# Extra PE warm-up matmuls at the ends of the projection and delta-key stages and before the expert combine, and the combine's first row tile loaded in column halves

A Trainium2 kernel in raw Bass, reviewed for correctness before it was run.

## The reference

~~~python
import jax
import jax.numpy as jnp
from jax import lax
import numpy as np
D_MODEL = 1024
BATCH = 1
SEQ = 1024
DEPTH = 2
CHUNK = 64
N_EVEN = (DEPTH + 1) // 2
N_ODD = DEPTH // 2
A_HEADS = 8
A_KV_HEADS = 2
A_HEAD_DIM = 64
A_WINDOW = 128
A_WIN_CHUNKS = A_WINDOW // CHUNK
ROPE_THETA = 10000.0
B_HEADS = 4
B_HEAD_DIM = 128
B_CONV = 4
NORM_EPS = 1e-6
C_WIDTH = D_MODEL
C_HEADS = 4
C_BLOCK = C_WIDTH // C_HEADS
C_CONV = 4
C_EXP = 8.0
N_GROUPS = 4
EXPERTS_PER_GROUP = 8
N_EXPERTS = N_GROUPS * EXPERTS_PER_GROUP
TOP_K_INNER = 2
D_EXPERT = 512
MOE_BLOCK = 128
DN_ALPHA = (2.0 * DEPTH) ** 0.25
DN_BETA = (8.0 * DEPTH) ** -0.25
LN_EPS = 1e-5
A_Q = A_HEADS * A_HEAD_DIM
A_KV = A_KV_HEADS * A_HEAD_DIM
B_W = B_HEADS * B_HEAD_DIM
HYB_IN = A_Q + 2 * A_KV + 4 * B_W + 2 * B_HEADS
HYB_MIX = A_Q + B_W
HYB_SPLITS = [A_Q, A_Q + A_KV, A_Q + 2 * A_KV, A_Q + 2 * A_KV + 3 * B_W,
              A_Q + 2 * A_KV + 4 * B_W, A_Q + 2 * A_KV + 4 * B_W + B_HEADS]
kernel_name = "hybrid_swa_deltanet_rglru_hmoe"
F32 = jnp.float32
def layer_norm(x, g, b):
    xf = x.astype(F32)
    mu = xf.mean(-1, keepdims=True)
    var = jnp.square(xf - mu).mean(-1, keepdims=True)
    return ((xf - mu) * lax.rsqrt(var + LN_EPS) * g.astype(F32) + b.astype(F32)).astype(x.dtype)
def causal_conv(x, w):
    k, c = w.shape
    return lax.conv_general_dilated(x, w[:, None, :].astype(x.dtype), window_strides=(1,),
                                    padding=[(k - 1, 0)], dimension_numbers=('NWC', 'WIO', 'NWC'),
                                    feature_group_count=c)
def rope(x, positions):
    half = x.shape[-1] // 2
    inv = ROPE_THETA ** (-jnp.arange(half, dtype=F32) / half)
    ang = positions.astype(F32)[..., None] * inv
    cos = jnp.cos(ang)[:, :, None, :]
    sin = jnp.sin(ang)[:, :, None, :]
    x1 = x[..., :half].astype(F32)
    x2 = x[..., half:].astype(F32)
    return jnp.concatenate([x1 * cos - x2 * sin, x2 * cos + x1 * sin], -1).astype(x.dtype)
def sliding_window_sink_attention(q, k, v, sinks):
    bn, s_len, h, hd = q.shape
    kv = k.shape[2]
    g = h // kv
    n = s_len // CHUNK
    qc = q.reshape(bn, n, CHUNK, kv, g, hd).astype(F32)
    def band(t):
        tc = t.reshape(bn, n, CHUNK, kv, hd).astype(F32)
        tc = jnp.pad(tc, ((0, 0), (A_WIN_CHUNKS - 1, 0), (0, 0), (0, 0), (0, 0)))
        return jnp.concatenate([tc[:, j:j + n] for j in range(A_WIN_CHUNKS)], axis=2)
    kb = band(k)
    vb = band(v)
    s = jnp.einsum('bnqkgd,bnjkd->bnkgqj', qc, kb) * (hd ** -0.5)
    key_chunk = (jnp.arange(n)[:, None] - (A_WIN_CHUNKS - 1)
                 + (jnp.arange(A_WIN_CHUNKS * CHUNK) // CHUNK)[None, :])
    valid = key_chunk >= 0
    s = jnp.where(valid[None, :, None, None, None, :], s, -jnp.inf)
    sink = sinks.astype(F32).reshape(kv, g)[None, None, :, :, None, None]
    m = jnp.maximum(s.max(-1, keepdims=True), sink)
    p = jnp.exp(s - m)
    denom = p.sum(-1, keepdims=True) + jnp.exp(sink - m)
    o = jnp.einsum('bnkgqj,bnjkd->bnqkgd', p / denom, vb)
    return o.reshape(bn, s_len, h * hd).astype(q.dtype)
def l2norm(x):
    return x * lax.rsqrt(jnp.sum(x * x, -1, keepdims=True) + NORM_EPS)
def gated_delta_rule(q, k, v, g, beta):
    bn, s_len, h, dk = q.shape
    dv = v.shape[-1]
    n = s_len // CHUNK
    def chunks(t):
        return t.reshape(bn, n, CHUNK, h, -1).transpose(0, 1, 3, 2, 4)
    q, k, v = chunks(q), chunks(k), chunks(v)
    g = g.reshape(bn, n, CHUNK, h).transpose(0, 1, 3, 2)
    beta = beta.reshape(bn, n, CHUNK, h).transpose(0, 1, 3, 2)
    g = jnp.cumsum(g, axis=-1)
    tri = jnp.tril(jnp.ones((CHUNK, CHUNK), bool))
    strict = jnp.tril(jnp.ones((CHUNK, CHUNK), bool), -1)
    decay = jnp.exp(jnp.where(tri, g[..., :, None] - g[..., None, :], -jnp.inf))
    k_beta = k * beta[..., None]
    lower = jnp.where(strict, jnp.einsum('bnhid,bnhjd->bnhij', k_beta, k) * decay, 0.0)
    eye = jnp.eye(CHUNK, dtype=F32)
    t_inv = lax.linalg.triangular_solve(eye + lower, jnp.broadcast_to(eye, lower.shape),
                                        left_side=True, lower=True, unit_diagonal=True)
    u = jnp.einsum('bnhij,bnhjd->bnhid', t_inv, v * beta[..., None])
    w = jnp.einsum('bnhij,bnhjd->bnhid', t_inv, k_beta * jnp.exp(g)[..., None])
    attn = jnp.einsum('bnhid,bnhjd->bnhij', q, k) * decay
    q_g = q * jnp.exp(g)[..., None]
    k_g = k * jnp.exp(g[..., -1:] - g)[..., None]
    g_last = jnp.exp(g[..., -1])
    def step(state, xs):
        qg_i, kg_i, u_i, w_i, attn_i, gl_i = xs
        v_new = u_i - jnp.einsum('bhcd,bhde->bhce', w_i, state)
        o = jnp.einsum('bhcd,bhde->bhce', qg_i, state) + jnp.einsum('bhij,bhje->bhie', attn_i, v_new)
        state = state * gl_i[..., None, None] + jnp.einsum('bhcd,bhce->bhde', kg_i, v_new)
        return state, o
    xs = tuple(jnp.moveaxis(t, 1, 0) for t in (q_g, k_g, u, w, attn, g_last))
    state0 = jnp.zeros((bn, h, dk, dv), F32)
    _, o = lax.scan(step, state0, xs)
    return o.transpose(1, 0, 3, 2, 4).reshape(bn, s_len, h, dv)
def hybrid_mixer(x, positions, w_in, sinks, conv_w, a_log, dt_bias, norm_g, w_out):
    bn, s_len, _ = x.shape
    proj = x @ w_in
    aq, ak, av, bqkv, bz, bbeta, ba = jnp.split(proj, HYB_SPLITS, axis=-1)
    q = rope(aq.reshape(bn, s_len, A_HEADS, A_HEAD_DIM), positions)
    k = rope(ak.reshape(bn, s_len, A_KV_HEADS, A_HEAD_DIM), positions)
    v = av.reshape(bn, s_len, A_KV_HEADS, A_HEAD_DIM)
    ya = sliding_window_sink_attention(q, k, v, sinks)
    qkv = jax.nn.silu(causal_conv(bqkv, conv_w).astype(F32))
    bq, bk, bv = jnp.split(qkv, [B_W, 2 * B_W], axis=-1)
    bq = l2norm(bq.reshape(bn, s_len, B_HEADS, B_HEAD_DIM)) * (B_HEAD_DIM ** -0.5)
    bk = l2norm(bk.reshape(bn, s_len, B_HEADS, B_HEAD_DIM))
    bv = bv.reshape(bn, s_len, B_HEADS, B_HEAD_DIM)
    beta = jax.nn.sigmoid(bbeta.astype(F32))
    g = -jnp.exp(a_log.astype(F32)) * jax.nn.softplus(ba.astype(F32) + dt_bias.astype(F32))
    o = gated_delta_rule(bq, bk, bv, g, beta)
    z = bz.reshape(bn, s_len, B_HEADS, B_HEAD_DIM).astype(F32)
    o = o * lax.rsqrt(jnp.mean(o * o, -1, keepdims=True) + NORM_EPS) * norm_g.astype(F32) * jax.nn.silu(z)
    yb = o.reshape(bn, s_len, B_W).astype(x.dtype)
    return jnp.concatenate([ya, yb], axis=-1) @ w_out
def rglru_mixer(x, w_in, conv_w, conv_b, w_a, b_a, w_x, b_x, lam, w_out):
    bn, s_len, _ = x.shape
    proj = x @ w_in
    xg, xr = jnp.split(proj, [C_WIDTH], axis=-1)
    xr = (causal_conv(xr, conv_w) + conv_b).astype(F32)
    xh = xr.reshape(bn, s_len, C_HEADS, C_BLOCK)
    r = jax.nn.sigmoid(jnp.einsum('bshi,hij->bshj', xh, w_a.astype(F32)).reshape(bn, s_len, C_WIDTH) + b_a)
    i = jax.nn.sigmoid(jnp.einsum('bshi,hij->bshj', xh, w_x.astype(F32)).reshape(bn, s_len, C_WIDTH) + b_x)
    log_a = -C_EXP * r * jax.nn.softplus(-lam.astype(F32))
    a = jnp.exp(log_a)
    b = jnp.sqrt(-jnp.expm1(2.0 * log_a)) * (i * xr)
    def combine(left, right):
        al, bl = left
        ar, br = right
        return al * ar, ar * bl + br
    _, h = lax.associative_scan(combine, (a, b), axis=1)
    y = jax.nn.gelu(xg.astype(F32)) * h
    return y.astype(x.dtype) @ w_out
def grouped_expert_ffn(xf, expert_idx, gate, w_gate, w_up, w_down):
    t_len, k_sel = expert_idx.shape
    d = xf.shape[-1]
    n_rows_used = t_len * k_sel
    flat_e = expert_idx.reshape(n_rows_used)
    flat_tok = jnp.arange(n_rows_used, dtype=jnp.int32) // k_sel
    flat_w = gate.reshape(n_rows_used).astype(F32)
    order = jnp.argsort(flat_e)
    se = flat_e[order]
    counts = jnp.bincount(flat_e, length=N_EXPERTS)
    padded = (counts + MOE_BLOCK - 1) // MOE_BLOCK * MOE_BLOCK
    start = jnp.cumsum(counts) - counts
    pad_end = jnp.cumsum(padded)
    pad_start = pad_end - padded
    dest = pad_start[se] + jnp.arange(n_rows_used, dtype=jnp.int32) - start[se]
    n_blocks = n_rows_used // MOE_BLOCK + N_EXPERTS
    n_rows = n_blocks * MOE_BLOCK
    row_tok = jnp.zeros((n_rows,), jnp.int32).at[dest].set(flat_tok[order])
    row_w = jnp.zeros((n_rows,), F32).at[dest].set(flat_w[order])
    block_e = jnp.minimum(jnp.searchsorted(pad_end, jnp.arange(n_blocks) * MOE_BLOCK, side='right'),
                          N_EXPERTS - 1)
    xb = xf[row_tok].reshape(n_blocks, MOE_BLOCK, d)
    def expert_block(args):
        xi, e = args
        hid = jax.nn.silu(xi @ w_gate[e]) * (xi @ w_up[e])
        return hid @ w_down[e]
    yb = lax.map(expert_block, (xb, block_e))
    yw = yb.reshape(n_rows, d).astype(F32) * row_w[:, None]
    return jax.ops.segment_sum(yw, row_tok, num_segments=t_len).astype(xf.dtype)
def hierarchical_moe(x, rg_w, rg_b, re_w, re_b, w_gate, w_up, w_down):
    bn, s_len, d = x.shape
    t_len = bn * s_len
    xf = x.reshape(t_len, d)
    xr = xf.astype(F32)
    tok = jnp.arange(t_len)
    group_logits = xr @ rg_w.astype(F32) + rg_b.astype(F32)
    group_prob = jax.nn.softmax(group_logits, axis=-1)
    g_top = jnp.argmax(group_logits, axis=-1)
    p_top = group_prob[tok, g_top]
    expert_logits = (xr @ re_w.astype(F32) + re_b.astype(F32)).reshape(t_len, N_GROUPS, EXPERTS_PER_GROUP)
    in_group = expert_logits[tok, g_top]
    top_v, top_i = lax.top_k(in_group, TOP_K_INNER)
    expert_idx = g_top[:, None].astype(jnp.int32) * EXPERTS_PER_GROUP + top_i.astype(jnp.int32)
    gate = p_top[:, None] * jax.nn.softmax(top_v, axis=-1)
    y = grouped_expert_ffn(xf, expert_idx, gate, w_gate, w_up, w_down)
    return y.reshape(bn, s_len, d)
def setup_inputs(seed: int = 0) -> dict:
    key = jax.random.key(seed)
    ks = jax.random.split(key, 32)
    def nrm(k, shape, fan_in, scale=1.0):
        return jax.random.normal(k, shape, F32) * (scale * fan_in ** -0.5)
    def small(k, shape, scale=0.01):
        return jax.random.normal(k, shape, F32) * scale
    x = jax.random.normal(ks[0], (BATCH, SEQ, D_MODEL), F32)
    offsets = jax.random.randint(ks[1], (BATCH, 1), 0, 4096, dtype=jnp.int32)
    positions = offsets + jnp.arange(SEQ, dtype=jnp.int32)[None, :]
    dt = jnp.exp(jax.random.uniform(ks[6], (N_EVEN, B_HEADS), F32, np.log(1e-3), np.log(1e-1)))
    u = jax.random.uniform(ks[16], (N_ODD, C_WIDTH), F32, 0.81, 0.998)
    a_base = u ** (1.0 / C_EXP)
    return {
        'x': x,
        'positions': positions,
        'hyb_w_in': nrm(ks[2], (N_EVEN, D_MODEL, HYB_IN), D_MODEL),
        'hyb_sinks': small(ks[3], (N_EVEN, A_HEADS), 0.5),
        'hyb_conv_w': nrm(ks[4], (N_EVEN, B_CONV, 3 * B_W), B_CONV),
        'hyb_a_log': jnp.log(jax.random.uniform(ks[5], (N_EVEN, B_HEADS), F32, 1.0, 16.0)),
        'hyb_dt_bias': dt + jnp.log(-jnp.expm1(-dt)),
        'hyb_norm_g': 1.0 + small(ks[7], (N_EVEN, B_HEAD_DIM), 0.02),
        'hyb_w_out': nrm(ks[8], (N_EVEN, HYB_MIX, D_MODEL), HYB_MIX, DN_BETA),
        'rec_w_in': nrm(ks[9], (N_ODD, D_MODEL, 2 * C_WIDTH), D_MODEL),
        'rec_conv_w': nrm(ks[10], (N_ODD, C_CONV, C_WIDTH), C_CONV),
        'rec_conv_b': small(ks[11], (N_ODD, C_WIDTH)),
        'rec_w_a': nrm(ks[12], (N_ODD, C_HEADS, C_BLOCK, C_BLOCK), C_BLOCK),
        'rec_b_a': small(ks[13], (N_ODD, C_WIDTH)),
        'rec_w_x': nrm(ks[14], (N_ODD, C_HEADS, C_BLOCK, C_BLOCK), C_BLOCK),
        'rec_b_x': small(ks[15], (N_ODD, C_WIDTH)),
        'rec_lambda': jnp.log(a_base) - jnp.log1p(-a_base),
        'rec_w_out': nrm(ks[17], (N_ODD, C_WIDTH, D_MODEL), C_WIDTH, DN_BETA),
        'moe_rg_w': nrm(ks[18], (DEPTH, D_MODEL, N_GROUPS), D_MODEL),
        'moe_rg_b': small(ks[19], (DEPTH, N_GROUPS)),
        'moe_re_w': nrm(ks[20], (DEPTH, D_MODEL, N_EXPERTS), D_MODEL),
        'moe_re_b': small(ks[21], (DEPTH, N_EXPERTS)),
        'moe_w_gate': nrm(ks[22], (DEPTH, N_EXPERTS, D_MODEL, D_EXPERT), D_MODEL),
        'moe_w_up': nrm(ks[23], (DEPTH, N_EXPERTS, D_MODEL, D_EXPERT), D_MODEL),
        'moe_w_down': nrm(ks[24], (DEPTH, N_EXPERTS, D_EXPERT, D_MODEL), D_EXPERT, DN_BETA),
        'ln_g': 1.0 + small(ks[25], (DEPTH, 2, D_MODEL), 0.02),
        'ln_b': small(ks[26], (DEPTH, 2, D_MODEL), 0.02),
    }
def reference(x, positions, hyb_w_in, hyb_sinks, hyb_conv_w, hyb_a_log, hyb_dt_bias, hyb_norm_g,
              hyb_w_out, rec_w_in, rec_conv_w, rec_conv_b, rec_w_a, rec_b_a, rec_w_x, rec_b_x,
              rec_lambda, rec_w_out, moe_rg_w, moe_rg_b, moe_re_w, moe_re_b, moe_w_gate, moe_w_up,
              moe_w_down, ln_g, ln_b):
    h = x
    for layer in range(DEPTH):
        i = layer // 2
        if layer % 2 == 0:
            mix = hybrid_mixer(h, positions, hyb_w_in[i], hyb_sinks[i], hyb_conv_w[i], hyb_a_log[i],
                               hyb_dt_bias[i], hyb_norm_g[i], hyb_w_out[i])
        else:
            mix = rglru_mixer(h, rec_w_in[i], rec_conv_w[i], rec_conv_b[i], rec_w_a[i], rec_b_a[i],
                              rec_w_x[i], rec_b_x[i], rec_lambda[i], rec_w_out[i])
        h = layer_norm(DN_ALPHA * h + mix, ln_g[layer, 0], ln_b[layer, 0])
        ffn = hierarchical_moe(h, moe_rg_w[layer], moe_rg_b[layer], moe_re_w[layer], moe_re_b[layer],
                               moe_w_gate[layer], moe_w_up[layer], moe_w_down[layer])
        h = layer_norm(DN_ALPHA * h + ffn, ln_g[layer, 1], ln_b[layer, 1])
    return h
_drawn_inputs = setup_inputs
def setup_inputs(seed=0):
    import zlib
    import numpy as np
    out = dict(_drawn_inputs(seed))
    spreads = {}
    factors = {'hyb_sinks': 31.003,
     'hyb_a_log': 3.641,
     'hyb_norm_g': 22.929,
     'rec_conv_b': 4.502,
     'rec_b_a': 64.0,
     'rec_b_x': 64.0,
     'moe_rg_b': 20.812,
     'moe_re_b': 21.608}
    for name, (base, spread) in spreads.items():
        noise = np.random.default_rng([zlib.crc32(name.encode()), seed]).standard_normal(out[name].shape)
        drawn = base * np.exp(spread * noise) if base else spread * noise
        out[name] = jnp.asarray(drawn.astype(out[name].dtype))
    for name, factor in factors.items():
        out[name] = (out[name] * factor).astype(out[name].dtype)
    return out
~~~

## The kernel before

This version passed the check below.

Parts that the change does not touch are left out, as marked.

~~~python
from contextlib import ExitStack
import numpy as np
import concourse.bass as bass
from concourse import mybir
from concourse.alu_op_type import AluOpType as ALU
ACT = mybir.ActivationFunctionType
F32 = mybir.dt.float32
F32R = mybir.dt.float32r
I32 = mybir.dt.int32
AX = mybir.AxisListType.X
P = 128
SEQ = 1024
D = 1024
NT = SEQ // P
KC = D // P
HALF = 512
A_HEADS, A_KV, A_HD = 8, 2, 64
B_HEADS = 4
CONV = 4
THETA = 10000.0
NORM_EPS, LN_EPS = 1e-6, 1e-5
ALPHA = 4.0 ** 0.25
GROUPS, PER_GROUP = 4, 8
EXPERTS = GROUPS * PER_GROUP
ROUTES = GROUPS + EXPERTS
F = 512
FC = F // P
OVERFLOW = 16
BLOCKS = EXPERTS + OVERFLOW
TABLE = BLOCKS + 2
NOBODY = 1 << 20
PIECE = 2048
RAW, EARLY, SPLIT = 6, 3, 4
ORDER = [("r", 0), ("q", 0), ("r", 1), ("q", 1), ("r", 2), ("q", 2), ("r", 3), ("r", 4), ("q", 3),
         ("k", 0), ("v", 0), ("k", 1), ("v", 1), ("k", 2), ("v", 2), ("k", 3), ("v", 3)]
N_CH = len(ORDER)
KIND = [kind for kind, _ in ORDER]
LAST_ROTARY = max(n for n in range(N_CH) if KIND[n] == "r")
def ahead(n, kinds):
    return sum(kind in kinds for kind in KIND[:n])
C_ID, C_UTRI, C_USTRICT, C_ONES = 0, P, 2 * P, 3 * P
C_AMASK = 4 * P
C_IOTA = C_AMASK + P
C_INV = C_IOTA + P
C_TOKEN = C_INV + 1
C_STEP = C_TOKEN + 2 * NT
C_DOWN = C_STEP + 8
N_CONST = C_DOWN + EXPERTS
R_SINK, R_ALOG, R_DT, R_NORM = 0, 8, 12, 16
R_ROUTE = 16 + P
N_ROW = R_ROUTE + 2 * ROUTES
def constants():
# ... lines 53 to 59 left out
    c[:, C_AMASK:C_AMASK + P] = np.where((i < P // 2) & (j < P // 2), -1e30, 0.0)
    half = A_HD // 2
    c[:, C_IOTA:C_IOTA + P] = j
    inv = np.float32(THETA) ** (-np.arange(half, dtype=np.float32) / np.float32(half))
    c[:, C_INV] = np.where(p % A_HD < half, -1.0, 1.0) * inv[p % half]
    for t in range(2 * NT):
        c[:, C_TOKEN + t] = t * P + p + 1
# ... lines 67 to 76 left out
def program(nc, a, out):
    ctx = ExitStack()
    with ctx:
        def sb(name, shape, dt=F32, scope=ctx):
            return scope.enter_context(nc.sbuf_tensor(name, shape, dt))
# ... lines 82 to 86 left out
        def sem(name):
            stage_sems.append(nc.alloc_semaphore(name))
# ... lines 89 to 93 left out
        h_dram = nc.dram_tensor("h_rows", (SEQ, D), F32, kind="Internal").ap()
        y_dram = nc.dram_tensor("expert_rows", (2 * SEQ, D), F32, kind="Internal").ap()
        ps = ctx.enter_context(nc.psum_tensor("ps", [P, 8, HALF], F32))
# ... lines 97 to 148 left out
def hybrid(m, w_out):
    nc, a, sb, sem = m.nc, m.a, m.sb, m.sem
    at_dram = nc.dram_tensor("key_products", (NT, B_HEADS, P // SUB, SUB, SUB), F32, kind="Internal").ap()
    bt_dram = nc.dram_tensor("beta_rows", (NT * B_HEADS, P), F32, kind="Internal").ap()
    t_dram = nc.dram_tensor("inverses", (2, NT, B_HEADS, P // SUB, SUB, SUB), F32, kind="Internal").ap()
# ... lines 154 to 177 left out
def project(m, qT, kT, v_tok, z, bkq, bkq_r, vb, vb_r, beta, g_raw):
    nc, a, sb, sem, ps, hT = m.nc, m.a, m.sb, m.sem, m.ps, m.hT
    scope = ExitStack()
    with scope:
# ... lines 182 to 193 left out
        LATER = LAST_ROTARY + 4
# ... lines 195 to 217 left out
        PI = float(np.float32(3.1415925))
        with nc.Block() as block:
# ... lines 220 to 235 left out
                    for b in range(4):
                        to, of = SUB * b, SUB * (b ^ 1)
                        sp.dma_start(sq[to:to + SUB, n % 2, :], raw[of:of + SUB, n % 2, CONV - 1:]).then_inc(s_rot[n % 2], 16)
                for n in range(N_CH):
                    if n >= 2:
                        sp.wait_ge(proj, 2 * NT + n - 1)
                    sp.dma_start(w_ch[:, n % 2], a["w_ch"][n]).then_inc(s_w[n % 2], 16)
                    if n >= 2 and KIND[n - 2] == "r":
                        turn_halves(n - 2)
            @block.tensor
            def _(pe):
                pe.wait_ge(s_wv, 16)
                for g in range(2 * NT):
                    t = g % NT
                    cols = slice(t * P, (t + 1) * P)
                    if t % 2 == 0:
                        if g < NT:
                            pe.wait_ge(s_x[t // 2], 16)
                        else:
                            pe.wait_ge(x_split, t + 2)
                    if g >= 4:
                        pe.wait_ge(evac, g - 3)
                    for c in range(KC):
                        if g == NT:
                            pe.wait_ge(z_split, c + 1)
                        if g < NT:
                            mm = pe.matmul(ps[:, g % 4, 0:P + 8], hT[:, c, cols], w_vs[:, c, :], start=(c == 0), stop=(c == KC - 1))
                        else:
                            mm = three(pe, ps[:, g % 4, :], (x_hi[c][:, cols], x_lo[:, c, cols]),
                                       (w_z_hi[:, c, :], w_z_lo[:, c, :]), c == 0, c == KC - 1)
                    mm.then_inc(proj, 1)
                def main(n):
                    pe.wait_ge(w_split, n + 1)
                    pe.wait_ge(evac, 2 * NT if n < 2 else 2 * NT + n - 1)
                    for c in range(KC):
                        for u in range(2):
                            cols = slice(u * HALF, (u + 1) * HALF)
                            mm = three(pe, ps[:, 2 * (n % 2) + u, :], (w_hi(n)[:, c, :], w_lo[:, n % 2, c, :]),
                                       (x_hi[c][:, cols], x_lo[:, c, cols]), c == 0, c == KC - 1)
                    mm.then_inc(proj, 1)
                def after(n):
                    if KIND[n] in "qk":
                        if ahead(n, "qk") == 0:
                            pe.wait_ge(s_in, 64)
                            pe.wait_ge(ones_out, 1)
                        pe.wait_ge(sq_split, ahead(n, "qk") + 1)
                    else:
                        pe.wait_ge(silu, ahead(n, "qkv") + 1)
                    if n >= 2:
                        pe.wait_ge(fin, n - 1)
                    b = 4 + 2 * (n % 2)
                    if KIND[n] in "qk":
                        for u in range(2):
                            cols = slice(u * HALF, (u + 1) * HALF)
                            pe.matmul(ps[:, b + u, :], ones[:], sq_hi[:, cols], start=True, stop=False)
                            mm = pe.matmul(ps[:, b + u, :], ones[:], sq_lo[:, n % 2, cols], start=False, stop=True)
                    else:
                        for t in range(NT):
                            mm = pe.transpose(ps[:, b + t // 4, (t % 4) * P:(t % 4 + 1) * P],
                                              sq[:, n % 2, t * P:(t + 1) * P], m.c(C_ID))
                    mm.then_inc(post, 1)
                for n in range(N_CH):
                    main(n)
                    if n and KIND[n - 1] != "r":
                        after(n - 1)
                after(N_CH - 1)
            @block.scalar
            def _(act):
                steps = Steps(act, s_act)
                def take_w(n):
                    act.wait_ge(s_w[n % 2], 16 * (n // 2 + 1))
                    if n >= LATER:
                        act.wait_ge(fin, LAST_ROTARY + 1)
                    act.activation(w_hi(n), w_ch[:, n % 2], ACT.Copy).then_inc(w_taken, 1)
                for g in range(2 * NT):
                    t = g % NT
                    if g < NT and g % 2 == 0:
                        q = g // 2
                        cols = slice(2 * q * P, 2 * (q + 1) * P)
                        act.wait_ge(s_x[q], 16)
                        for chunks, high in x_hi_parts:
                            act.activation(high[:, :, cols], hT[:, chunks, cols], ACT.Copy).then_inc(x_taken, 1)
                    if g == NT - 2:
                        for c in range(KC):
                            act.wait_ge(s_wz[c // 4], 16)
                            act.activation(w_z_hi[:, c, :], w_z[:, c, :], ACT.Copy).then_inc(z_taken, 1)
                    if g == NT:
                        take_w(0)
                        take_w(1)
                    act.wait_ge(proj, g + 1)
                    if g < NT:
                        steps.link(act.activation(v_tok[:, t, :], ps[:, g % 4, 0:P], ACT.Copy))
                        act.activation(small[:, t, :], ps[:, g % 4, P:P + 8], ACT.Copy).then_inc(evac, 1)
                    else:
                        act.activation(z[:, t, :], ps[:, g % 4, :], ACT.Silu).then_inc(evac, 1)
                act.wait_ge(ang, 1)
                act.activation(sin, sin, ACT.Sin).then_inc(trig, 1)
                act.activation(cos, cos, ACT.Sin).then_inc(trig, 1)
                act.wait_ge(evac, NT)
                act.activation(beta[:], small[:, :, 0:4], ACT.Sigmoid).then_inc(soft_out, 1)
                act.wait_ge(soft_in, 1)
                act.activation(soft[:, 1, :], soft[:, 1, :], ACT.Exp, scale=-1.0).then_inc(soft_out, 1)
                act.wait_ge(s_in, 64)
                act.activation(soft[:, 5, 0:4], m.rows[:, R_ALOG:R_ALOG + 4], ACT.Exp).then_inc(soft_out, 1)
                act.activation(ones[:], m.c(C_ONES), ACT.Copy).then_inc(ones_out, 1)
                act.wait_ge(zero, 1)
                def root(n):
                    act.wait_ge(post, ahead(n, "qkv") + 1)
                    act.wait_ge(fin, n)
                    act.activation(tmp.rearrange("p (u f) -> p u f", u=2), ps[:, 4 + 2 * (n % 2):6 + 2 * (n % 2), :],
                                   ACT.Sqrt, bias=eps[:, 0:1]).then_inc(rooted, 1)
                for n in range(N_CH):
                    act.wait_ge(proj, 2 * NT + n + 1)
                    if n >= 2 and KIND[n - 2] == "r":
                        act.wait_ge(fin, n - 1)
                    elif n >= 2:
                        act.wait_ge(conv, ahead(n - 2, "qkv") + 1)
                    act.activation(raw[:, n % 2, CONV - 1:].rearrange("p (u f) -> p u f", u=2),
                                   ps[:, 2 * (n % 2):2 * (n % 2) + 2, :], ACT.Copy).then_inc(evac, 1)
                    if n and KIND[n - 1] in "qk":
                        root(n - 1)
                    if n + 2 < N_CH:
                        take_w(n + 2)
                    kind, i = ORDER[n]
                    if kind != "r":
                        act.wait_ge(conv, ahead(n, "qkv") + 1)
                        if kind != "v":
                            kq = int(kind == "q")
                            steps.link(act.activation(bkq[:, kq, i, :], acc, ACT.Silu))
                            act.activation(sq[:, n % 2, :], bkq[:, kq, i, :], ACT.Square).then_inc(silu, 1)
                            act.wait_ge(silu, ahead(n, "qkv") + 1)
                            summed = [b for b in range(n) if KIND[b] in "qk"]
                            if summed:
# ... lines 369 to 472 left out
def attention(m, qT, kT, v_tok, inverse, joins):
    nc, sb, sem, ps, hT = m.nc, m.sb, m.sem, m.ps, m.hT
    scope = ExitStack()
    C = P // 2
    with scope:
# ... lines 478 to 488 left out
        with nc.Block() as block:
# ... lines 490 to 509 left out
            def _(pe):
                def scores(t):
                    if t >= 2:
                        pe.wait_ge(expd, t - 1)
                    for i in range(4):
                        for g in range(A_KV):
                            b = 64 * g
                            for half in range(2):
                                q = slice(t * P + C * half, t * P + C * (half + 1))
                                out = ps[C * half:C * (half + 1), 2 * (t % 2) + g, i * P:(i + 1) * P]
                                if t == 0 and half == 0:
                                    for part in range(2):
                                        pe.matmul(out[:, C * part:C * (part + 1)], qT[b:b + 64, i, q], kT[b:b + 64, 0:C],
                                                  start=True, stop=True)
                                else:
                                    first = t * P - C + C * half
                                    mm = pe.matmul(out, qT[b:b + 64, i, q], kT[b:b + 64, first:first + P], start=True, stop=True)
                    mm.then_inc(scored, 1)
# ... lines 528 to 544 left out
                def values(t):
# ... lines 546 to 552 left out
                    for g in range(A_KV):
                        for half, v in enumerate((v_back, v_tok)):
                            for odd in range(2):
                                q = slice(C * half, C * (half + 1))
                                mm = pe.matmul(out[C * odd:C * (odd + 1), 2 * g:2 * g + 2, q], v[:, t, 64 * g:64 * g + 64],
                                               pT[:, t % 2, 4 * g + odd:4 * g + 4:2, q], start=True, stop=True)
# ... lines 559 to 622 left out
                def copy_share(t):
                    act.wait_ge(spread, t + 1)
                    if t >= 2:
                        act.wait_ge(y_done, t - 1)
                    act.activation(share[:, t % 2, :], ps[:, 7, :], ACT.Copy).then_inc(share_out, 1)
                for t in range(NT + 1):
                    if t == NT - 1:
                        inverse.turn(act)
                    if t < NT:
                        exps(t)
                    if t:
                        copy_p(t - 1)
                        copy_share(t - 1)
SUB = 32
def delta_keys(m, bkq, kbg, kg, attnT, beta, g_raw, Gc, glast, at_dram, bt_dram, s_sys, joins, inverse):
    nc, sb, sem, ps = m.nc, m.sb, m.sem, m.ps
    scope = ExitStack()
    H = B_HEADS
    with scope:
        decay = sb("dk_decay", [P, 2, H, P], scope=scope)
        expg = sb("dk_expg", [P, 2, H, P], scope=scope)
        kgs = sb("dk_kgs", [P, 2, H], scope=scope)
        ends = sb("dk_ends", [P, 2, H], scope=scope)
        bg = sb("dk_bg", [P, NT, H], scope=scope)
        bT = sb("dk_beta_t", [NT * H, P], scope=scope)
        summed, gc_out, bg_exp, bg_out, b_turned, bt_out = (sem(f"dk_{x}") for x in
            ("summed", "gc", "bg_exp", "bg", "b_turned", "bt"))
        gb, relu, gexp, diff, expd, masked, qg_out = (sem(f"dk_{x}") for x in
            ("gb", "relu", "gexp", "diff", "exp", "mask", "qg"))
        kk, k_turned, at_out, attn_out, keys_out = (sem(f"dk_{x}") for x in ("kk", "k_turned", "at", "attn", "keys"))
        bank = lambda b: ps[:, b, :].rearrange("p (h w) -> p h w", w=P)
        col = lambda x: x[:, :, None].to_broadcast([P, H, P])
        span = lambda t: slice(t * P, (t + 1) * P)
        with nc.Block() as block:
            @block.tensor
            def _(pe):
                pe.matmul(ps[:, 0, 0:NT * H], m.c(C_UTRI), g_raw[:].rearrange("p t h -> p (t h)"),
                          start=True, stop=True).then_inc(summed, 1)
                pe.transpose(ps[0:NT * H, 7, 0:P], beta[:].rearrange("p t h -> p (t h)"), m.c(C_ID)).then_inc(b_turned, 1)
                pe.wait_ge(gc_out, 1)
                def decays(t):
                    if t >= 2:
                        pe.wait_ge(gexp, t - 1)
                    for hd in range(H):
                        mm = pe.matmul(ps[:, 4 * (t % 2), hd * P:(hd + 1) * P],
                                       Gc[:, t, hd:hd + 1].to_broadcast([P, P]), m.c(C_ID), start=True, stop=True)
                    mm.then_inc(gb, 1)
                decays(0)
                for t in range(NT):
                    j = t % 2
                    if t + 1 < NT:
                        decays(t + 1)
                    if t >= 2:
                        pe.wait_ge(attn_out, t - 1)
                    for hd in range(H):
                        mm = pe.matmul(ps[:, 4 * j + 1 + hd // 2, (hd % 2) * 2 * P:(hd % 2 + 1) * 2 * P]
                                       .rearrange("p (a w) -> p a w", a=2),
                                       bkq[:, 0, hd, span(t)], bkq[:, :, hd, span(t)], start=True, stop=True)
                    mm.then_inc(kk, 1)
                    if t == 1:
                        pe.wait_ge(bt_out, 1)
                    if t >= 2:
                        pe.wait_ge(keys_out, t - 1)
                    for hd in range(H):
                        mm = pe.transpose(ps[:, 4 * j + 3, hd * P:(hd + 1) * P], bkq[:, 0, hd, span(t)], m.c(C_ID))
                    mm.then_inc(k_turned, 1)
            @block.scalar
            def _(act):
                act.wait_ge(b_turned, 1)
                act.activation(bT[:], ps[0:NT * H, 7, 0:P], ACT.Copy).then_inc(bt_out, 1)
                act.wait_ge(gc_out, 1)
                act.activation(bg[:], Gc[:], ACT.Exp).then_inc(bg_exp, 1)
                for t in range(NT):
                    j = t % 2
                    g = bank(4 * j)
                    act.wait_ge(gb, t + 1)
                    if t >= 2:
                        act.wait_ge(attn_out, t - 1)
                        act.wait_ge(qg_out, t - 1)
                        act.wait_ge(keys_out, t - 1)
                    for hd in range(H):
                        act.activation(decay[:, j, hd], g[:, hd], ACT.Relu, scale=-1.0, bias=Gc[:, t, hd:hd + 1]
                                       ).then_inc(relu, 1)
                    act.activation(expg[:, j], g, ACT.Exp)
                    act.activation(glast[:, t], g[:, :, P - 1], ACT.Exp)
                    act.activation(ends[:, j], g[:, :, P - 1], ACT.Copy).then_inc(gexp, 1)
                    act.wait_ge(diff, t + 1)
                    act.activation(kgs[:, j], kgs[:, j], ACT.Exp)
                    act.wait_ge(relu, H * (t + 1))
                    act.activation(decay[:, j], decay[:, j], ACT.Exp, scale=-1.0).then_inc(expd, 1)
            @block.gpsimd
            def _(pool):
                for x in (joins.T, joins.TT, joins.C5):
                    pool.memset(x, 0.0).then_inc(joins.zero, 1)
                inverse.clear(pool)
                for t in range(NT):
                    j = t % 2
                    pool.wait_ge(expd, t + 1)
                    pool.tensor_tensor(decay[:, j], decay[:, j], m.cst[:, None, C_UTRI:C_UTRI + P].to_broadcast([P, H, P]),
                                       ALU.mult).then_inc(masked, 1)
                    pool.wait_ge(gexp, t + 1)
                    pool.wait_ge(kk, t + 1)
                    pool.tensor_tensor(bkq[:, 1, :, span(t)], bkq[:, 1, :, span(t)], expg[:, j], ALU.mult).then_inc(qg_out, 1)
            @block.vector
            def _(v):
                v.wait_ge(summed, 1)
                v.tensor_copy(Gc[:].rearrange("p t h -> p (t h)"), ps[:, 0, 0:NT * H]).then_inc(gc_out, 1)
                v.wait_ge(bg_exp, 1)
                v.tensor_tensor(bg[:], bg[:], beta[:], ALU.mult).then_inc(bg_out, 1)
                v.wait_ge(gc_out, 1)
                def last_gap(t):
                    v.wait_ge(gexp, t + 1)
                    v.tensor_tensor(kgs[:, t % 2], ends[:, t % 2], Gc[:, t], ALU.subtract).then_inc(diff, 1)
                last_gap(0)
                v.wait_ge(bg_out, 1)
                for t in range(NT):
                    j = t % 2
                    v.wait_ge(k_turned, t + 1)
                    v.tensor_tensor(kbg[:, t], bank(4 * j + 3), col(bg[:, t]), ALU.mult)
                    v.wait_ge(expd, t + 1)
                    v.tensor_tensor(kg[:, t], bank(4 * j + 3), col(kgs[:, j]), ALU.mult).then_inc(keys_out, 1)
                    if t + 1 < NT:
                        if t:
                            v.wait_ge(keys_out, t)
                        last_gap(t + 1)
                    v.wait_ge(masked, t + 1)
                    both = ps[:, 4 * j + 1:4 * j + 3, :].rearrange("p b (h a w) -> p (b h) a w", a=2, w=P)
                    v.tensor_tensor(bkq[:, 0, :, span(t)], both[:, :, 0, :], decay[:, j], ALU.mult).then_inc(at_out, 1)
                    v.tensor_tensor(attnT[:, :, span(t)], both[:, :, 1, :], decay[:, j], ALU.mult).then_inc(attn_out, 1)
            @block.sync
            def _(sp):
                sp.wait_ge(bt_out, 1)
                sp.dma_start(bt_dram, bT[:]).then_inc(s_sys, 16)
# ... lines 756 to 825 left out
def delta_net(m, z, bkq, vb, kbg, kg, attnT, beta, glast, joins, w_out):
    nc, sb, sem, ps, hT = m.nc, m.sb, m.sem, m.ps, m.hT
    scope = ExitStack()
    H = B_HEADS
    PAIRS = NT // 2
    with scope:
        def tile(name, k=2):
            return sb(name, [P, k, H, P], scope=scope)
        C = P // 2
# ... lines 835 to 838 left out
        UPPER, LOWER = BLOCKS_64
# ... lines 840 to 850 left out
        XB, TB = (lambda t: 2 * (t % 2)), (lambda t: 2 * (t % 2) + 1)
        KV, OB, YB = 4, (lambda t: 5 + t % 2), 7
# ... lines 853 to 1054 left out
def recurrent(m, gate, gate_r, w_first):
    nc, a, sb, sem, ps, hT = m.nc, m.a, m.sb, m.sem, m.ps, m.hT
    scope = ExitStack()
    with scope:
# ... lines 1059 to 1080 left out
        N = 2 * KC
        ROWS = {1: (0,), 2: (1,), 3: (2, 3), 4: (4,), 5: (5, 6), 6: (7,)}
        with nc.Block() as block:
# ... lines 1084 to 1103 left out
            def _(pe):
# ... lines 1105 to 1117 left out
                def gates_of(c):
# ... lines 1119 to 1121 left out
                    for x in range(2):
# ... lines 1123 to 1129 left out
                        mm.then_inc(ax_mm, 1)
                idle(m, pe, 7, 2)
                for n in range(KC):
                    project_chunk(n)
# ... lines 1134 to 1198 left out
            def _(v):
# ... lines 1200 to 1271 left out
                gate_chunk(KC - 1)
def idle(m, pe, bank, n):
    for _ in range(n):
        pe.matmul(m.ps[:, bank, :], m.c(C_ID), m.cst[:, 0:HALF], start=True, stop=True)
# ... lines 1276 to 1322 left out
def mix_and_route(m, layer, raw, landed, y, route, half_there):
# ... lines 1324 to 1326 left out
    with scope:
# ... lines 1328 to 1356 left out
        LOW, HIGH = slice(0, KC // 2), slice(KC // 2, KC)
        span = lambda t: slice(t * P, (t + 1) * P)
        LAST = NT - 1
# ... lines 1360 to 1363 left out
        BATCHES = [slice(0, 4), slice(4, 7), slice(7, 8)]
        LG, RK = slice(0, 4 * ROUTES), slice(4 * ROUTES, 4 * (ROUTES + EXPERTS))
        where = lambda k, part, n: ps[:, 6 + k % 2, part].rearrange("p (t r) -> p t r", t=4)[:, 0:n, :]
        batch_of = lambda t: 0 if t < 4 else 1 if t < LAST else 2
        SPLIT_FROM = LAST - 1
        FIRST_ROWS = len(order) - 3
        with nc.Block() as block:
# ... lines 1371 to 1394 left out
            def _(pe):
# ... lines 1396 to 1436 left out
                def table(k):
# ... lines 1438 to 1442 left out
                    if k == 2:
                        mm.then_inc(tabled, 1)
                idle(m, pe, 7, 2 if half_there else 5)
                for t in range(NT):
                    pe.wait_ge(y_split, t + 1)
# ... lines 1448 to 1470 left out
                rank(1)
                idle(m, pe, 1, 2)
                turn(LAST)
                pe.wait_ge(summed, 2 * NT)
                table(0)
                logits(LAST)
                table(1)
                idle(m, pe, 1, 1)
                rank(2)
                idle(m, pe, 1, 1)
                table(2)
            @block.vector
# ... lines 1483 to 1643 left out
class Overflow:
# ... lines 1645 to 1709 left out
    def assign(self, v):
        m, link = self.m, self.steps.link
        NK, NB = 2 * NT, self.NB
# ... lines 1713 to 1748 left out
def expert_blocks(m, layer, raw, landed, route, out, w_next):
# ... lines 1750 to 1752 left out
    with scope:
# ... lines 1754 to 1803 left out
        with nc.Block() as block:
# ... lines 1805 to 1871 left out
            def _(pe):
# ... lines 1873 to 1884 left out
                def out_of_hidden(p, c0):
                    pe.wait_ge(split, p.number() + 1)
                    for c in range(c0, c0 + 2):
                        for half in range(2):
                            at = (c - c0) * D + half * HALF
                            cols = slice(at, at + HALF)
                            mm = three(pe, ps[:, 6 + half, :], (hid_hi[:, c, :], hid_lo[:, c, :]),
                                       (w_hi[:, p.split, cols], w_lo[:, p.split, cols]), c == 0, c == FC - 1)
                    mm.then_inc(used, 1)
# ... lines 1894 to 1920 left out
                over.count(pe)
                idle(m, pe, 7, 3)
                turn_x(0, 1)
                r = every_block(pe, body, between)
# ... lines 1925 to 1986 left out
                    v.wait_ge(silu, b + 1)
                    v.wait_ge(used, done)
                    v.tensor_tensor(hid, act_g, ps[:, 3, :], ALU.mult).then_inc(hid_out, 1)
                def rest_hidden(b):
                    v.wait_ge(h_high, b + 1)
                    v.tensor_tensor(hid_lo[:].rearrange("p c w -> p (c w)"), ps[:, 4, :],
                                    hid_hi[:].bitcast(F32).rearrange("p c w -> p (c w)"), ALU.subtract).then_inc(h_split, 1)
                def body(q, j):
                    b = 2 * q + j
                    if not first(q, j):
                        rest(Piece(q, j, 0))
                        multiply(b - 1, 4 if start(q) else 12 * q + 6 * j - 4)
                    for k in range(EARLY - 1 if first(q, j) else 1, 4):
                        rest(Piece(q, j, k))
                        if first(q, j) and k == 2:
                            over.places(v)
                        if first(q, j) and k == 3:
                            over.assign(v)
                    if not first(q, j):
                        rest(Piece(q, j, 4))
                        rest_hidden(b - 1)
                        rest(Piece(q, j, 5))
                    rest_x(b + 1, 1 - j)
                def between(b):
                    if b == 1:
                        over.finish(v)
                    if b == 2:
                        over.gate(v)
                over.offsets(v)
                rest(Piece(0, 0, 0))
                over.firsts(v)
                rest(Piece(0, 0, 1))
                rest_x(0, 0)
                r = every_block(v, body, between)
                multiply(2 * r + 1, 12 * r + 8)
                rest(Piece(r, 2, 0))
                rest(Piece(r, 2, 1))
                rest_hidden(2 * r + 1)
                normalise(v)
def combine(m, layer, out, w_next, scope, y, ln, rows_there):
    nc, a, sb, sem, ps, h, hT = m.nc, m.a, m.sb, m.sem, m.ps, m.h, m.hT
    n_ = lambda x: f"{x}_c{layer}"
    last = out is not None
    diag = sb(n_("diag"), [P, NT, 2, P], scope=scope)
    ln_col = None if last else sb(n_("ln_col"), [P, 2, KC], scope=scope)
    stats = sb(n_("stats"), [P, 2, 17], scope=scope)
    eps = sb(n_("eps"), [P, 1], scope=scope)
    s_y = [[sem(n_(f"y{k}_in{t}")) for k in range(2)] for t in range(NT)]
    s_next = sem(n_("next_w_in"))
    s_ln, spread, mixed, summed, varied, rooted, scaled, normed, high_normed = (sem(n_(x)) for x in
        ("ln_in", "spread", "mixed", "summed", "varied", "rooted", "scaled", "normed", "high_normed"))
    gained, ready, last_ready, turned, copied, high_out, stored, s_dve = (sem(n_(x)) for x in
        ("gained", "ready", "last_ready", "turned", "ht_out", "high_out", "stored", "dve"))
    LAST = NT - 1
    span = lambda t: slice(t * P, (t + 1) * P)
    half = lambda hf: slice(hf * HALF, (hf + 1) * HALF)
    def add_shift(pool):
        if last:
            pool.wait_ge(s_ln, 16)
            for t in range(LAST):
                pool.wait_ge(gained, t + 1)
                pool.tensor_tensor(h[:, t, :], h[:, t, :], ln[:, 1, :], ALU.add).then_inc(ready, 1)
    def transfer(sp):
        sp.wait_ge(rows_there, 1)
        rows = m.y_dram.rearrange("(k t p) d -> t k p d", k=2, p=P)
        for t in range(NT):
            for k in range(2):
                sp.dma_start(y[:, t, k, :], rows[t, k]).then_inc(s_y[t][k], 16)
            if t == 0 and last:
                sp.dma_start(ln[:], a["ln"][layer, 1].partition_broadcast(P)).then_inc(s_ln, 16)
            if t == 1 and not last:
                sp.dma_start(ln_col[:], a["ln_mid"]).then_inc(s_ln, 16)
        if not last:
            for n in range(2):
                sp.dma_start(w_next[:, n], a["rec_w_ch"][n]).then_inc(s_next, 16)
            sp.wait_ge(s_next, 32)
        else:
            for t in range(LAST):
                sp.wait_ge(ready, t + 1)
                sp.dma_start(out[0][span(t), :], h[:, t, :]).then_inc(stored, 16)
            for hf in range(2):
                sp.wait_ge(last_ready, hf + 1)
                sp.dma_start(out[0][span(LAST), half(1 - hf)], h[:, LAST, half(1 - hf)]).then_inc(stored, 16)
            sp.wait_ge(stored, 16 * (NT + 1))
    def mix_and_turn(pe):
        def mix(t):
            pe.wait_ge(spread, t + 1)
            for hf in range(2):
                if t >= 2:
                    pe.wait_ge(summed, 2 * (t - 2) + hf + 1)
                for k in range(2):
                    if hf == 0:
                        pe.wait_ge(s_y[t][k], 16)
                    mm = pe.matmul(ps[:, 2 * (t % 2) + hf, :], diag[:, t, k, :], y[:, t, k, half(hf)],
                                   start=(k == 0), stop=(k == 1))
                mm.then_inc(mixed, 1)
        def turn(t):
            pe.wait_ge(normed, t + 1)
            if t == LAST:
                pe.wait_ge(high_normed, 1)
            if t >= 2:
                pe.wait_ge(copied, t - 1)
            for c in range(KC):
                mm = pe.transpose(ps[:, 4 + 2 * (t % 2) + c // 4, (c % 4) * P:(c % 4 + 1) * P], h[:, t, c::KC], m.c(C_ID))
            mm.then_inc(turned, 1)
        idle(m, pe, 5, 6)
        for t in range(NT):
            mix(t)
            if t >= 2 and not last:
                turn(t - 2)
        if not last:
            turn(LAST - 1)
            turn(LAST)
    def normalise(v):
        steps = Steps(v, s_dve)
        link = steps.link
        link(v.memset(eps[:], LN_EPS))
        for t in range(NT):
            for k in range(2):
                ins = v.tensor_scalar(diag[:, t, k, :], m.c(C_ID), m.gates[:, k, t:t + 1], None, ALU.mult)
            ins.then_inc(spread, 1)
        def gain(t, cols=slice(0, D)):
            v.tensor_tensor(h[:, t, cols], h[:, t, cols], ln[:, 0, cols], ALU.mult).then_inc(gained, 1)
        def scale_last(st):
            v.wait_ge(scaled, NT)
            v.tensor_scalar(h[:, LAST, HALF:], h[:, LAST, HALF:], st[:, 15:16], st[:, 16:17], ALU.mult, ALU.add
                            ).then_inc(high_normed, 1)
        for t in range(NT):
            st = stats[:, t % 2]
            for hf in range(2):
                x = h[:, t, half(hf)]
                v.wait_ge(mixed, 2 * t + hf + 1)
                v.scalar_tensor_tensor(x, x, ALPHA, ps[:, 2 * (t % 2) + hf, :], ALU.mult, ALU.add).then_inc(summed, 1)
                v.wait_ge(summed, 2 * t + hf + 1)
                ins = v.bn_stats(st[:, 6 * hf:6 * hf + 6], x)
            link(ins)
            v.bn_aggr(st[:, 12:14], st[:, 0:12]).then_inc(varied, 1)
            if t and last:
                if t == 1:
                    v.wait_ge(s_ln, 16)
                v.wait_ge(normed, t)
                gain(t - 1)
            v.wait_ge(rooted, t + 1)
            link(v.reciprocal(st[:, 15:16], st[:, 14:15]))
            v.tensor_scalar(st[:, 16:17], st[:, 12:13], st[:, 15:16], -1.0, ALU.mult, ALU.mult).then_inc(scaled, 1)
        scale_last(st)
        v.wait_ge(high_normed, 1)
        if last:
            for n, cols in enumerate((half(1), half(0))):
                if n:
                    v.wait_ge(normed, NT)
                gain(LAST, cols)
                v.wait_ge(gained, LAST + n + 1)
                v.tensor_tensor(h[:, LAST, cols], h[:, LAST, cols], ln[:, 1, cols], ALU.add).then_inc(last_ready, 1)
        else:
            v.wait_ge(s_ln, 16)
            v.wait_ge(turned, NT)
            for c in range(4, KC):
                ins = v.tensor_scalar(hT[:, c, span(LAST)], ps[:, 7, (c - 4) * P:(c - 3) * P],
                                      ln_col[:, 0, c:c + 1], ln_col[:, 1, c:c + 1], ALU.mult, ALU.add)
            ins.then_inc(high_out, 1)
    def root_and_evict(act):
        def evict(t):
            if t == 0:
                act.wait_ge(s_ln, 16)
            act.wait_ge(turned, t + 1)
            for c in range(KC if t < LAST else 4):
                ins = act.activation(hT[:, c, span(t)], ps[:, 4 + 2 * (t % 2) + c // 4, (c % 4) * P:(c % 4 + 1) * P],
                                     ACT.Identity, scale=ln_col[:, 0, c:c + 1], bias=ln_col[:, 1, c:c + 1])
            ins.then_inc(copied, 1)
        for t in range(NT):
            st = stats[:, t % 2]
            act.wait_ge(varied, t + 1)
            act.activation(st[:, 14:15], st[:, 13:14], ACT.Sqrt, bias=eps[:, 0:1]).then_inc(rooted, 1)
            act.wait_ge(scaled, t + 1)
            cols = half(0) if t == LAST else slice(0, D)
            act.activation(h[:, t, cols], h[:, t, cols], ACT.Identity, scale=st[:, 15:16], bias=st[:, 16:17]
                           ).then_inc(normed, 1)
# ... lines 2165 to 2207 left out
def kernel(**inputs):
# ... lines 2209 to 2212 left out
    a = {k: nc.dram_tensor(f"in_{k}", v.shape, mybir.dt.from_np(v.dtype), kind="ExternalInput").ap() for k, v in arrays.items()}
    out = nc.dram_tensor("out", (1, SEQ, D), F32, kind="ExternalOutput").ap()
# ... lines 2215 to 2218 left out
~~~

## The change

The change keeps the tensor engine's clock warm across stage boundaries by issuing dummy matmuls: six after the projection, four after the delta keys, and ten instead of six before the combine. It also shortens the start of the combine. The first token tile's expert rows arrive as two 512-column halves per route, so the first mixing matmuls can begin when the left halves are in. The remaining tiles keep one full-width transfer per route.

~~~diff
--- before.py
+++ after.py
@@ -298,8 +298,9 @@
                     main(n)
                     if n and KIND[n - 1] != "r":
                         after(n - 1)
                 after(N_CH - 1)
+                idle(m, pe, 2, 6)
             @block.scalar
             def _(act):
                 steps = Steps(act, s_act)
                 def take_w(n):
@@ -685,8 +686,10 @@
                         pe.wait_ge(keys_out, t - 1)
                     for hd in range(H):
                         mm = pe.transpose(ps[:, 4 * j + 3, hd * P:(hd + 1) * P], bkq[:, 0, hd, span(t)], m.c(C_ID))
                     mm.then_inc(k_turned, 1)
+                pe.wait_ge(gexp, NT)
+                idle(m, pe, 4, 4)
             @block.scalar
             def _(act):
                 act.wait_ge(b_turned, 1)
                 act.activation(bT[:], ps[0:NT * H, 7, 0:P], ACT.Copy).then_inc(bt_out, 1)
@@ -2049,10 +2052,11 @@
     def transfer(sp):
         sp.wait_ge(rows_there, 1)
         rows = m.y_dram.rearrange("(k t p) d -> t k p d", k=2, p=P)
         for t in range(NT):
-            for k in range(2):
-                sp.dma_start(y[:, t, k, :], rows[t, k]).then_inc(s_y[t][k], 16)
+            for cols in ((half(0), half(1)) if t == 0 else (slice(0, D),)):
+                for k in range(2):
+                    sp.dma_start(y[:, t, k, cols], rows[t, k][:, cols]).then_inc(s_y[t][k], 16)
             if t == 0 and last:
                 sp.dma_start(ln[:], a["ln"][layer, 1].partition_broadcast(P)).then_inc(s_ln, 16)
             if t == 1 and not last:
                 sp.dma_start(ln_col[:], a["ln_mid"]).then_inc(s_ln, 16)
@@ -2074,10 +2078,10 @@
             for hf in range(2):
                 if t >= 2:
                     pe.wait_ge(summed, 2 * (t - 2) + hf + 1)
                 for k in range(2):
-                    if hf == 0:
-                        pe.wait_ge(s_y[t][k], 16)
+                    if hf == 0 or t == 0:
+                        pe.wait_ge(s_y[t][k], 16 * (hf + 1))
                     mm = pe.matmul(ps[:, 2 * (t % 2) + hf, :], diag[:, t, k, :], y[:, t, k, half(hf)],
                                    start=(k == 0), stop=(k == 1))
                 mm.then_inc(mixed, 1)
         def turn(t):
@@ -2088,9 +2092,9 @@
                 pe.wait_ge(copied, t - 1)
             for c in range(KC):
                 mm = pe.transpose(ps[:, 4 + 2 * (t % 2) + c // 4, (c % 4) * P:(c % 4 + 1) * P], h[:, t, c::KC], m.c(C_ID))
             mm.then_inc(turned, 1)
-        idle(m, pe, 5, 6)
+        idle(m, pe, 5, 10)
         for t in range(NT):
             mix(t)
             if t >= 2 and not last:
                 turn(t - 2)
~~~

## The check

The check is the build for the chip, then a run in the instruction-level simulator with its race detector on. The run must end, and the outputs must be finite and agree with the reference within bounds. The ways it can end:

A. it passes
B. a data race: two accesses to the same memory (SBUF, PSUM or DRAM) that nothing orders, a PSUM bank conflict among them
C. a semaphore race: a wait that different increments can meet, or an increment or clear that is not ordered with a wait and can change what the wait sees
D. deadlock or hang: instructions wait on each other for ever, whether the build finds the cycle, the simulator stops, or the run times out
E. NaN or inf turns up in an output or on the way
F. wrong values: finite, but they differ from the reference by more than the check allows
G. a read of memory that was never written or still holds another tile's data, or an access out of bounds
H. the build refuses the kernel: no space, an operand or instruction that the hardware rules do not allow, or a check of the builder such as low-precision accumulation
I. the chip stops the program with an error

## The review, before the run

**Projection, `idle(m, pe, 2, 6)`.** This writes bank 2 with no wait of its own.
- With `N_CH` = 17, `main(16)` writes banks 0 and 1, and `after(16)` writes banks 4 and 5. Banks 2 and 3 last held chunk 15, which ACT copies into `raw`.
- Before the idle, `after(16)` waits for `silu` to reach `ahead(16, "qkv") + 1` = 12. ACT reaches that activation only after `act.wait_ge(conv, 12)`, and the convolution consumes `raw` behind `evac`. The read of bank 2 is therefore finished.
- The next writer of bank 2 is PE again, and PE runs matmuls in order. `start=True, stop=True` leaves no open group. The constants it reads are already in use by PE. Safe.

**Delta keys, `pe.wait_ge(gexp, NT)` then `idle(m, pe, 4, 4)`.**
- `gexp` rises once per trip on the `ends` copy, so it reaches exactly 8.
- Bank 4 is written only by `decays(t)` for odd t, last at t = 7. Only ACT reads it, and the `ends` copy is its last read of the bank. The existing `pe.wait_ge(gexp, t - 1)` relies on the same ordering.
- ACT's trip 7 needs `gb` 8 and `attn_out`, `qg_out` and `keys_out` at 6. All of these follow from PE work issued before the new wait, so there is no cycle.
- The key products use banks 1, 2, 5 and 6, and the transposes use 3 and 7. Safe.

**Combine, ten idles instead of six.** They use the same bank 5, the same place and the same operands, so no new hazard appears.

**Combine, shapes and totals.** `rows[t, k][:, cols]` is [128, 512] and matches `y[:, t, k, cols]`. Each `s_y[0][k]` receives 2 × 16 = 32, and PE waits for 16, then 32. For t ≥ 1, the wait is 16 at `hf == 0` and covers the whole row. Nothing hangs on a missing count, and the arithmetic is unchanged.

**Combine, what the 16 means. This deserves the least trust.** For t = 0, SP issues left k0, left k1, right k0, right k1 with no wait between them. Both transfers of one k do `.then_inc(s_y[t][k], 16)` on the same semaphore.

PE then does `pe.wait_ge(s_y[t][k], 16 * (hf + 1))`, which is 16 for the left half, while the right-half transfer may already be in flight. The Trainium skill's page "DMA: Bandwidth & Descriptors" says a transfer's 16 is built from engines that finish independently. Two transfers in flight on one semaphore can thus satisfy the first threshold together. For example, 12 increments from the left half and 4 from the right make 16 while part of the left half is still missing. Being on one SP queue does not order completions.

The wait at 32 is sound because it needs everything. The wait at 16 does not identify its producer, and the matmul behind it reads `y[:, 0, k, half(0)]`.

The surrounding code avoids this pattern:
- `s_y` was one semaphore per (t, k), with one transfer each.
- `s_next` is waited on only at its full total of 32.
- The third and later transfers on `s_w` are issued only behind `sp.wait_ge(proj, 2 * NT + n - 1)`, so the earlier transfer on that semaphore has already been consumed.

No line orders the right half's increment after PE's wait for 16. A separate semaphore per half would close it. The detector should report this as an ambiguous wait. A plain data race on `y` is the other way the same defect could be described. If the simulator lands one queue's transfers strictly in order and the detector accepts that, the version passes.

Chances: A 0.20, B 0.08, C 0.67, D 0.01, E 0.01, F 0.01, G 0.01, H 0.01, I 0.00.

Forecast: C.

## The result

The version failed with a semaphore race.

~~~text
SemaphoreRace: PE (I-6524) waits for semaphore $156 y0_in0_c0 >= 16, which can be met by SP (I-5639) (incremented it to 16) and also by SP (I-5641) (incremented it to 32): on hardware the wait may pass after either.
~~~

## The repair

A later version passed the same check. Against the failing version:

~~~diff
--- before.py
+++ after.py
@@ -2030,38 +2030,42 @@
     nc, a, sb, sem, ps, h, hT = m.nc, m.a, m.sb, m.sem, m.ps, m.h, m.hT
     n_ = lambda x: f"{x}_c{layer}"
     last = out is not None
     diag = sb(n_("diag"), [P, NT, 2, P], scope=scope)
     ln_col = None if last else sb(n_("ln_col"), [P, 2, KC], scope=scope)
     stats = sb(n_("stats"), [P, 2, 17], scope=scope)
     eps = sb(n_("eps"), [P, 1], scope=scope)
     s_y = [[sem(n_(f"y{k}_in{t}")) for k in range(2)] for t in range(NT)]
     s_next = sem(n_("next_w_in"))
+    s_y_high = [sem(n_(f"y{k}_high_in")) for k in range(2)]
     s_ln, spread, mixed, summed, varied, rooted, scaled, normed, high_normed = (sem(n_(x)) for x in
         ("ln_in", "spread", "mixed", "summed", "varied", "rooted", "scaled", "normed", "high_normed"))
     gained, ready, last_ready, turned, copied, high_out, stored, s_dve = (sem(n_(x)) for x in
         ("gained", "ready", "last_ready", "turned", "ht_out", "high_out", "stored", "dve"))
     LAST = NT - 1
     span = lambda t: slice(t * P, (t + 1) * P)
     half = lambda hf: slice(hf * HALF, (hf + 1) * HALF)
     def add_shift(pool):
         if last:
             pool.wait_ge(s_ln, 16)
             for t in range(LAST):
                 pool.wait_ge(gained, t + 1)
                 pool.tensor_tensor(h[:, t, :], h[:, t, :], ln[:, 1, :], ALU.add).then_inc(ready, 1)
     def transfer(sp):
         sp.wait_ge(rows_there, 1)
         rows = m.y_dram.rearrange("(k t p) d -> t k p d", k=2, p=P)
         for t in range(NT):
-            for cols in ((half(0), half(1)) if t == 0 else (slice(0, D),)):
+            for k in range(2):
+                cols = half(0) if t == 0 else slice(0, D)
+                sp.dma_start(y[:, t, k, cols], rows[t, k][:, cols]).then_inc(s_y[t][k], 16)
+            if t == 0:
                 for k in range(2):
-                    sp.dma_start(y[:, t, k, cols], rows[t, k][:, cols]).then_inc(s_y[t][k], 16)
+                    sp.dma_start(y[:, 0, k, half(1)], rows[0, k][:, half(1)]).then_inc(s_y_high[k], 16)
             if t == 0 and last:
                 sp.dma_start(ln[:], a["ln"][layer, 1].partition_broadcast(P)).then_inc(s_ln, 16)
             if t == 1 and not last:
                 sp.dma_start(ln_col[:], a["ln_mid"]).then_inc(s_ln, 16)
         if not last:
             for n in range(2):
                 sp.dma_start(w_next[:, n], a["rec_w_ch"][n]).then_inc(s_next, 16)
             sp.wait_ge(s_next, 32)
         else:
@@ -2073,20 +2077,22 @@
                 sp.dma_start(out[0][span(LAST), half(1 - hf)], h[:, LAST, half(1 - hf)]).then_inc(stored, 16)
             sp.wait_ge(stored, 16 * (NT + 1))
     def mix_and_turn(pe):
         def mix(t):
             pe.wait_ge(spread, t + 1)
             for hf in range(2):
                 if t >= 2:
                     pe.wait_ge(summed, 2 * (t - 2) + hf + 1)
                 for k in range(2):
-                    if hf == 0 or t == 0:
-                        pe.wait_ge(s_y[t][k], 16 * (hf + 1))
+                    if hf == 0:
+                        pe.wait_ge(s_y[t][k], 16)
+                    elif t == 0:
+                        pe.wait_ge(s_y_high[k], 16)
                     mm = pe.matmul(ps[:, 2 * (t % 2) + hf, :], diag[:, t, k, :], y[:, t, k, half(hf)],
                                    start=(k == 0), stop=(k == 1))
                 mm.then_inc(mixed, 1)
         def turn(t):
             pe.wait_ge(normed, t + 1)
             if t == LAST:
                 pe.wait_ge(high_normed, 1)
             if t >= 2:
                 pe.wait_ge(copied, t - 1)
~~~

## Which parts matter

Each of these was run through the same check:

- only the part of the repair at lines 2039 to 2039 (from `s_ln, spread, mixed, summed, varied, rooted, scaled, normed, high_norm`) of the failing version: failed with a semaphore race, as before
- the repair without its part at lines 2056 to 2058 (from `for cols in ((half(0), half(1)) if t == 0 else (slice(0, D),)):`) of the failing version: failed with a semaphore race, as before
- the repair without its part at lines 2082 to 2083 (from `if hf == 0 or t == 0:`) of the failing version: deadlocked ("DeadlockException: Deadlock detected! / simulate(): machine quiescent with 29 timeline(s) still parked — deadlock: /   core 0 I-6528: parked on DeviceAcquire { device: Engine { engine: PE, component: WAIT_STAGE }, role: OTHER, parts: DeviceParts { mask: 65535, mode: 0 } }")

## Why

**The fault.** For the first row tile, SP issues four transfers with no wait among them. The loop is `for cols in ((half(0), half(1)) if t == 0 else (slice(0, D),)):`, with `for k in range(2):` inside it. The order is left half of k 0, left half of k 1, right half of k 0, right half of k 1.

Each transfer ends in `.then_inc(s_y[t][k], 16)`. The left and right halves of one k therefore raise the same semaphore, which goes to 16 and then 32.

In `mix(0)`, PE runs `pe.wait_ge(s_y[t][k], 16 * (hf + 1))`. At `hf` 0 it asks for 16, then reads `y[:, 0, k, half(0)]`. Nothing makes SP hold back the right half until that wait has passed. Both transfers can be in flight while PE waits, so a count of 16 does not show that the left half has landed.

**The message.** The name `y0_in0_c0` comes from `sem(n_(f"y{k}_in{t}"))` and means k 0, tile 0, layer 0. Only two transfers raise that semaphore. "SP (I-5639) (incremented it to 16)" is thus the left half, and "SP (I-5641) (incremented it to 32)" is the right half. PE's only wait for 16 on this semaphore is the `hf` 0 wait with k 0. The tool reports that it "can be met by" either transfer. The increments did arrive in issue order in the simulator; the objection is that nothing enforces that order. The later wait for 32 needs both transfers in full and is not named.

**The repair.** Three parts work together:
- It declares `s_y_high = [sem(n_(f"y{k}_high_in")) for k in range(2)]`.
- SP sends the right halves of tile 0 with `.then_inc(s_y_high[k], 16)` and leaves one transfer on each `s_y[t][k]`.
- PE waits for `s_y[t][k]` at 16 before the left half, and `elif t == 0: pe.wait_ge(s_y_high[k], 16)` before the right.

Every such wait now has exactly one transfer that can meet it, and needs all 16 of its increments. This is a cure: the transfers stay split, stay in the same order and may still overlap.

**What the runs of parts show.**
- The declaration alone failed as before, since nothing used the new semaphores.
- Without the change to `transfer`, the same race remained. Both halves still raised `s_y[0][k]`, and PE still waited for 16.
- Without the change to the waits, the run deadlocked. In code order, PE first waits for 16 on `s_y[0][0]` and `s_y[0][1]` at `hf` 0, then for 32 on `s_y[0][0]` at `hf` 1. With the right half moved to `s_y_high`, that semaphore stops at 16, and no later SP line raises it. The deadlock text names PE's wait stage but no semaphore, so this is read from the code.

**What has nothing to do with it.** The three `idle` changes and `pe.wait_ge(gexp, NT)` are untouched by the repair, and the repaired version passes with them. The column split itself also stays.

**Not settled.** The tool stopped at one wait. The same code covers k 1 and any other layer's call of `combine`, and was presumably exposed there too, but no report shows it.

## On a chip

It can do harm: the Trainium skill's page "DMA: Bandwidth & Descriptors" says a transfer's engines finish independently, and reports stale data on trn2 when two in-flight transfers shared one semaphore. Early completions of the right half could fill the count to 16 while part of the left half is missing, so the first mixing matmuls could read old bytes of `y`. No chip run of this kernel is shown.

## The review in hindsight

The review forecast C and named the wait that the tool reported. The deciding step was to go past the totals, which balance at 32, and ask what a count of 16 proves: "The wait at 16 does not identify its producer". It worked the case out as 12 increments from one half plus 4 from the other, and separated this wait from the sound one at 32.

Its comparison with `s_next`, waited on only at its full total, and with `s_w`, whose later transfers are held back by `proj`, showed that these two places in the kernel keep to the rule the change broke. Its proposed remedy, a separate semaphore per half, is the repair that passed.

It also cleared the `idle` additions by bank and by count, and the repaired version passes with them. The runs show no flaw in the review.

## What to carry to other kernels

When one DMA is split into several so that a consumer can start sooner, check the semaphore as well as the total. If the pieces share it and may be in flight together, an intermediate threshold does not say which piece has landed.

Give each piece that is waited on separately its own semaphore, or wait for the sum of every transfer that may be in flight on it. Either way, check that no later transfer on that semaphore can start before the transfers that the wait counts have landed. Change the increments and the waits together: here, moving only the increments left a wait for 32 on a semaphore that stops at 16, and that run deadlocked.
